# A change to a kernel

A Trainium2 kernel in raw Bass. Each change is traced through the code before it is run; then its result is given, and at the end why.

## The inputs

From the reference program:

~~~python
D_MODEL = 2048
BATCH = 1
SEQ = 256
DEPTH = 1
N_HEADS_ATTN = 8
HEAD_DIM = 128
N_IDX_HEADS = 16
IDX_DIM = 64
TOPK_MAX = 256
Q_BLOCK = 128
N_RET_HEADS = 8
RET_QK_DIM = 128
RET_V_DIM = 256
RET_CHUNK = 128
N_MEM = 256
N_MEM_HEADS = 4
MEM_HEAD_DIM = 256
D_FF = -(-8 * D_MODEL // (3 * 256)) * 256
ROPE_THETA = 10000.0
EPS = 1e-6
N_BRANCHES = 3
A_WIDTH = N_HEADS_ATTN * HEAD_DIM
IDX_Q_WIDTH = N_IDX_HEADS * IDX_DIM
RET_QK_WIDTH = N_RET_HEADS * RET_QK_DIM
RET_V_WIDTH = N_RET_HEADS * RET_V_DIM
MEM_WIDTH = N_MEM_HEADS * MEM_HEAD_DIM
COL_SIZES = (A_WIDTH, A_WIDTH, A_WIDTH, IDX_Q_WIDTH, IDX_DIM, N_IDX_HEADS,
             RET_QK_WIDTH, RET_QK_WIDTH, RET_V_WIDTH, RET_V_WIDTH, MEM_WIDTH, N_BRANCHES * D_MODEL)
COL_SPLITS = tuple(sum(COL_SIZES[:i + 1]) for i in range(len(COL_SIZES) - 1))
IN_COLS = sum(COL_SIZES)
DEPTH_2 = 2
N_A = DEPTH_2 // 2
N_B = DEPTH_2 - N_A
SSM_WIDTH = D_MODEL
SSM_GROUP = 16
SSM_GROUPS = SSM_WIDTH // SSM_GROUP
N_KV = 4
def setup_inputs(seed=0):
    out = dict(first_inputs(seed))
    for name, value in second_inputs(seed + 1).items():
        if name != "x":
            out[name + "_2"] = value
    return out
def setup_inputs(seed=0):
    import zlib
    import numpy as np
    out = dict(_drawn_inputs(seed))
    spreads = {}
    factors = {'g_mem': 6.442,
     'norm_g_2': 8.0,
     'mod_b_2': 8.0,
     'ssm_lam_re_2': 64.0,
     'ssm_lam_im_2': 3.712,
     'ssm_log_step_2': 4.01,
     'ssm_b_re_2': 5.117,
     'ssm_b_im_2': 4.981,
     'ssm_c_re_2': 5.218,
     'ssm_c_im_2': 5.082,
     'ssm_w_glu_2': 3.71,
     'ssm_b_glu_2': 8.0,
     'kv_norm_g_2': 8.0,
     'kv_mod_b_2': 8.0,
     'cmp_pe_2': 8.0,
     'cmp_w1_2': 2.725,
     'cmp_b1_2': 34.723,
     'cmp_b2_2': 64.0,
     'final_norm_g_2': 8.162}
    for name, (base, spread) in spreads.items():
        noise = np.random.default_rng([zlib.crc32(name.encode()), seed]).standard_normal(out[name].shape)
        drawn = base * np.exp(spread * noise) if base else spread * noise
        out[name] = __import__('jax').numpy.asarray(drawn.astype(out[name].dtype))
    for name, factor in factors.items():
        out[name] = (out[name] * factor).astype(out[name].dtype)
    return out
~~~

## The kernel

This version passes the check below. Parts that the changes do not touch are left out, as marked.

~~~python
from contextlib import ExitStack
import concourse.bass as bass
import numpy as np
from concourse import mybir
F32 = mybir.dt.float32
F32R = mybir.dt.float32r
I32 = mybir.dt.int32
ALU = mybir.AluOpType
ACT = mybir.ActivationFunctionType
AX = mybir.AxisListType.X
P = 128
S = 256
D = 2048
# ... lines 14 to 23 left out
N_CMP = (S - CMP_LEN) // CMP_STRIDE + 1
# ... lines 25 to 35 left out
PIECES = ["s5_scale", "s5_shift", "s5_gate", "kv_shift", "kv_scale", "nsa_shift", "nsa_scale", "nsa_gate"]
# ... lines 37 to 105 left out
SSM_CHUNKS, PAIRS = D // P, 4
# ... lines 107 to 118 left out
S5_PAIRS = SSM_CHUNKS * PAIRS
# ... lines 120 to 276 left out
class Steps:
    def __init__(self, eng, sem):
        self.eng, self.sem, self.n, self.i, self.stride = eng, sem, 0, None, 0
    def __call__(self, ins):
        ins.then_inc(self.sem, 1)
# ... lines 282 to 289 left out
def program(nc, A, out, x_kept):
    with ExitStack() as ctx:
        def sb(name, shape):
            return ctx.enter_context(nc.sbuf_tensor(name, shape, F32))
        def sem(name):
            return ctx.enter_context(nc.semaphore(name))
# ... lines 296 to 345 left out
        psum = ctx.enter_context(nc.psum_tensor("psum", [P, 8, CHUNK], F32))
# ... lines 347 to 370 left out
        direct = area(110, 256)[:, 0:32]
# ... lines 372 to 378 left out
        ssm_kept = nc.dram_tensor("ssm_kept", (SSM_CHUNKS, P, 1024), F32, kind="Internal").ap()
        a_wide = nc.dram_tensor("a_wide", (SSM_CHUNKS, P, 256), F32, kind="Internal").ap()
        frac_kept = nc.dram_tensor("frac_kept", (SSM_CHUNKS, P, 512), F32, kind="Internal").ap()
# ... lines 382 to 384 left out
        b_turned = [x.rearrange("p (a n) -> p a n", a=2) for x in (early[:, 1792:2048], area(111, 256))]
# ... lines 386 to 393 left out
        def ssm_w(cc):
            return kept(cc)[:, 512:1024].rearrange("p (k q c) -> p k q c", k=4, q=PAIRS)
# ... lines 396 to 413 left out
        TMP = (4, 5, 6)
# ... lines 415 to 429 left out
        def stream_bank(b):
            return psum[:, b % 4, :]
        def side_bank(n):
            return psum[:, 4 + n % 4, :]
        landed = [sem(f"ring_half{s}_landed") for s in range(2 * RING)]
        units_done, first_tile_done = sem("units_done"), sem("first_tile_done")
        hi_made = sem("hi_made")
        cut_done = sem("cut_done")
        rounded = sem("rounded")
        evacuated = [sem(f"stream_bank{b}_evacuated") for b in range(4)]
        side_done = sem("side_done")
        side_read = [sem(f"side_bank{b}_read") for b in range(4)]
        consts_landed, tables_landed, x_landed = sem("consts_landed"), sem("tables_landed"), sem("x_landed")
        mem_landed = [sem(f"mem_half{h}_landed") for h in range(2)]
        mem_factor = sem("mem_factor")
        decay_landed, rows_landed = sem("decay_landed"), sem("rows_landed")
        norm_squares, norm_mean, norm_root, norm_scaled = (sem("norm_" + n) for n in ("squares", "mean", "root", "scaled"))
        x1_factor = sem("x1_factor")
        roped, idx_added = sem("roped"), sem("idx_added")
        head_max, head_exp, head_prob = sem("head_max"), sem("head_exp"), sem("head_prob")
        ret_var, ret_root, ret_gated = sem("ret_var"), sem("ret_root"), sem("ret_gated")
        res_mean, res_root, res_added = sem("res_mean"), sem("res_root"), sem("res_added")
        act_ready, trig_done, s5_ready = sem("c_act_ready"), sem("trig_done"), sem("s5_ready")
        act_steps, dve_steps, pool_steps = sem("act_steps"), sem("dve_steps"), sem("pool_steps")
        ang_ready, rope_ready = sem("ang_ready"), sem("rope_ready")
        hn_whole = sem("hn_whole")
        mod_gain, gate_kept, gate_landed = sem("mod_gain"), sem("gate_kept"), sem("gate_landed")
# ... lines 457 to 463 stand in the diff
            sem("ssm_" + n) for n in ("in", "prod", "back", "direct", "y"))
        cmp_vblock, v_zero, o_added = sem("cmp_vblock"), sem("v_zero"), sem("o_added")
        out_ready, out_stored = sem("out_ready"), sem("out_stored")
        late_landed, y_hi, y_cut, hn_hi, hn_cut = (sem(n) for n in ("late_landed", "y_hi", "y_cut", "hn_hi", "hn_cut"))
        s5_raw_landed, x_again_landed, final_row_landed = sem("s5_raw_landed"), sem("x_again_landed"), sem("final_row_landed")
        consts_made, res_squares = sem("consts_made"), sem("res_squares")
        few_hi, few_cut = sem("few_hi"), sem("few_cut")
        wide_copied, rope_swapped, cin_made = (sem(n) for n in ("wide_copied", "rope_swapped", "cin_made"))
        ik_copied = sem("ik_copied")
        glu_gate, sel_ready, ssm_gelu, glu_cut = sem("glu_gate"), sem("sel_ready"), sem("ssm_gelu"), sem("glu_cut")
        pos_landed, s5_params, mix_part = sem("pos_landed"), sem("s5_params"), sem("mix_part")
        mem_factors, mem_factor_row = stat[:, 48:48 + TT], work[:, TMP[0], 0:S]
        mem_diagonal = work[:, TMP[1], 0:S].rearrange("p (t s) -> p t s", t=TT)
        p_cmp = work[:, TMP[0], 0:2 * P]
        few_w = {"ngate": (w_ng, 3 * NQ, area(16, 1024), area(20, 1024))}
        few = {"idx_w": early[:, 0:S], "ngate": work[:, TMP[2], 0:S]}
        def ik_parts(of, g, h):
            cols = of[:, g % RING, h * HALF:(h + 1) * HALF].rearrange("p (k n) -> p k n", n=P)
            return cols[:, :, 0:64], cols[:, :, 64:64 + N_IDX]
        def iw_half(h):
            return w_iw[:, h * KT // 2:(h + 1) * KT // 2, :]
        def written(n):
            return side_done, n + 1
        def read(n):
# ... lines 488 to 494 left out
        def emptied(b):
            of, count = EMPTIED[b]
            return evacuated[of], count
# ... lines 498 to 508 left out
        def last_banks(phase):
            return [emptied(B0[phase] + NB[phase] - 1 - i) for i in range(min(4, NB[phase]))]
# ... lines 511 to 521 left out
        def y_bank(cc):
            return B0["ss"] + 4 * (cc + 1) + 2
        def prep_bank(cc):
            return B0["ss"] + 4 * cc + 3
# ... lines 526 to 569 left out
        def _(pe):
# ... lines 571 to 577 left out
            def free_bank(b, i=None, uses=0):
                if b >= 4:
                    pe.wait_ge(*emptied(b - 4))
                return stream_bank(b)
# ... lines 582 to 603 left out
            def wide_unit(phase, u, x):
                b = B0[phase] + u
                for h in range(2):
                    slot = cut_half(phase, u, h)
                    if h == 0:
                        bank = free_bank(b)
# ... lines 610 to 622 left out
            def first_wide_pair(phase, x):
                for h in range(2):
                    slots = [cut_half(phase, u, h) for u in range(2)]
                    if h == 0:
                        banks = [free_bank(B0[phase] + u) for u in range(2)]
# ... lines 628 to 642 left out
            def t_unit(phase, u, x, i=None, per=0, uses=0, own_bank=None):
                b, half = (B0[phase] + u // 2, (u % 2) * S) if own_bank is None else (own_bank, 0)
                for h in range(2):
                    slot = cut_half(phase, u, h, i, per)
                    if h == 0:
                        bank = free_bank(b, i, uses) if half == 0 else stream_bank(b)
# ... lines 649 to 659 left out
            def n_unit(phase, u, x, kg, groups, b, i=None, per=0, uses=0):
                if kg == 0:
                    free_bank(b, i, uses)
                    free_bank(b + 1, i, uses)
                for h in range(2):
                    slot = cut_half(phase, u, h, i, per)
                    for kk in range(h * KG // 2, (h + 1) * KG // 2):
                        for w in operand[phase](kg * KG + kk) if u == kg and phase in operand else []:
                            pe.wait_ge(*w)
                        for t in range(TT):
                            for n, (part, w) in enumerate(((0, hi), (0, ring), (1, hi))):
# ... lines 671 to 673 left out
                                mm = pe.matmul(stream_bank(b + t), r32(x[part][:, kg * KG + kk, t * P:(t + 1) * P]),
# ... lines 675 to 677 left out
            def first_pair(phase, x, b):
                turns = {(0, 1, 1): NORM_X1[2:4], (1, 0, 0): NORM_X1[4:6], (1, 1, 0): NORM_X1[6:]}
                for t in range(TT):
                    bank = free_bank(b + t)
# ... lines 682 to 697 left out
            def last_pair(phase, u, x, groups, b):
                for t in range(TT):
                    for n_unit_, kg in ((u, groups - 2), (u + 1, groups - 1)):
                        for h in range(2):
# ... lines 702 to 705 left out
                            for kk in range(h * KG // 2, (h + 1) * KG // 2):
                                cols = slice(kk * CHUNK, (kk + 1) * CHUNK)
                                for n, (part, w) in enumerate(((0, hi), (0, ring), (1, hi))):
                                    mm = pe.matmul(stream_bank(b + t), r32(x[part][:, kg * KG + kk, t * P:(t + 1) * P]),
# ... lines 710 to 793 left out
            def side(step):
# ... lines 795 to 830 left out
                elif kind in ("idx_w_back", "ngate_back"):
                    m = N_IDX if kind == "idx_w_back" else 3 * NQ
                    bank = free_side(n)
                    pe.wait_ge(*(emptied(B0["ik"]) if kind == "idx_w_back" else read(SIDE[("ngate", 0)])))
# ... lines 835 to 837 left out
                elif kind == "idx":
# ... lines 839 to 845 left out
                    for t in range(TT):
                        for r, bank in enumerate(banks):
                            rows = slice(64 * r, 64 * r + 64)
                            mm = pe.matmul(rows_of(bank, t), iqT[rows, h // 2, t * P:(t + 1) * P],
                                           ikT[rows, r, 0:(t + 1) * P], start=True, stop=True)
# ... lines 851 to 932 left out
                elif kind == "turn_act":
                    part = step[1] // 2 >= FF_GROUPS[0]
                    _, b, made = ffn_place(("ff0", "ff1")[part], 8 * (step[1] // 2 - part * FF_GROUPS[0]))
                    for t in range(TT):
                        pe.wait_ge(*emptied(b + 2 + t))
                    turn_tokens(made, step[1] % 2, n)
                elif kind in ("turn_y", "turn_mix", "turn_o"):
# ... lines 940 to 944 left out
                    else:
                        for t in range(TT):
                            pe.wait_ge(*emptied(B0["mix"] + 4 * (3 * (j // 2) + 2) + 2 + t))
# ... lines 948 to 1000 left out
                elif kind == "cmp_values":
                    g, t = step[1:]
                    a = HEADS[("cmp_logits", g)]
                    bank = free_side(n)
                    pe.wait_ge(*read(SIDE[("cmp_turn", g)]))
                    if g == 0:
                        pe.wait_ge(cmp_vblock, 1)
                    pe.matmul(bank, work[:, probT[a % 2], t * P:(t + 1) * P], v_blocks[:, g, :], start=True,
                              stop=True).then_inc(side_done, 1)
                else:
                    raise ValueError(kind)
            def steps(todo):
                for step in todo:
                    if step[0] == "unit":
                        plain_unit(step[1], step[2])
                    elif step[0] == "norm" and (step[1] == "x1" or step[1] in FIRST.values() and step[2] >= TURNS_BEFORE):
                        continue
                    elif step[0] not in LOCAL:
                        side(step)
            pe.wait_ge(consts_made, CONSTS_MADE)
            pe.wait_ge(consts_landed, 32)
            steps(MIXER)
            steps(MIX + OUT + BEFORE_FFN)
            for part in FFN:
                steps(part)
            def prepare(cc):
                bank = free_bank(prep_bank(cc))
                pe.wait_ge(*kept_landed(cc))
                for part in range(2):
                    mm = pe.transpose(bank[:, 256 + part * P:256 + (part + 1) * P], ssm_b(cc, 1)[:, part, :], ident[:, :])
                mm.then_inc(ssm_prepared, 1)
            def inputs(cc):
                pe.wait_ge(ssm_u_ready, cc + 1)
                pe.wait_ge(*kept_landed(cc))
                if cc:
                    pe.wait_ge(ssm_prod, cc)
                else:
                    for w in last_reads([SIDE[s] for s in BEFORE_S5]):
                        pe.wait_ge(*w)
                for part in range(2):
                    for s, b in enumerate((ssm_b(cc, 0), ssm_b(cc, 1))):
                        for q in range(PAIRS):
                            rows = slice(32 * q, 32 * q + 32)
                            mm = pe.matmul(psum[:, 4 + q, part * HS:(part + 1) * HS], b[rows, part, :],
# ... lines 1045 to 1051 stand in the diff
                        rows = slice(32 * q, 32 * q + 32)
                        mm = pe.matmul(bank[rows, 256:288], b_turned[cc % 2][:, m, rows], ssm_w(cc)[:, m, q, :],
                                       start=(m == 0), stop=(m == 1))
                mm.then_inc(ssm_direct, 1)
            def outputs(cc):
                bank = free_bank(y_bank(cc))
                pe.wait_ge(ssm_back, cc + 1)
                for k in range(2):
# ... lines 1060 to 1066 stand in the diff
                for k in range(2):
                    for q in range(PAIRS):
                        mm = pe.matmul(bank[32 * q:32 * q + 32, 1:HS], ssm_w(cc)[:, 2 + k, q, :],
                                       back_q[0][:, q, k, 0:HS - 1], start=False, stop=(k == 1))
                mm.then_inc(ssm_y, 1)
            prepare(0)
            steps(BEFORE_S5)
            t_unit("su", 0, h3T, own_bank=su_bank(0))
            prepare(1)
            inputs(0)
            direct_terms(0)
            for cc in range(SSM_CHUNKS):
                if cc + 1 < SSM_CHUNKS:
                    t_unit("su", cc + 1, h3T, own_bank=su_bank(cc + 1))
                if cc + 2 < SSM_CHUNKS:
                    prepare(cc + 2)
                t_unit("sz", cc, h3T, own_bank=sz_bank(cc))
                if cc + 1 < SSM_CHUNKS:
                    inputs(cc + 1)
                    direct_terms(cc + 1)
                outputs(cc)
            steps(S5_GLU + S5_OUT)
            steps(NSA)
            steps(NSA_OUT)
        @block.scalar
        def _(act):
            did = Steps(act, act_steps)
            for h in range(2):
                cols = slice(h * (D // 2), (h + 1) * (D // 2))
                for t in range(TT):
                    act.dma_start(mem_in[:, t, cols], A["mem"][t * P:(t + 1) * P, cols]).then_inc(mem_landed[h], 16)
            act.dma_start(cst[:, 128:896], A["cst"][:, 128:896]).then_inc(tables_landed, 16)
            act.dma_start(early[:, 0:512], A["early"]).then_inc(tables_landed, 16)
            def load_root_table():
                did(act.activation(stat[:, 44:45], ones[:, 0:1], ACT.Sqrt))
                did.wait()
            def root(n_norm, t):
                act.wait_ge(norm_mean, TT * n_norm + t + 1)
                act.activation(stat[:, 2 + t:3 + t], stat[:, 2 + t:3 + t], ACT.Sqrt).then_inc(norm_root, 1)
            def squares(tag, src, junk):
                for t in range(TT):
                    if t:
                        act.wait_ge(norm_squares, SQUARES[tag] - 1)
# ... lines 1110 to 1146 left out
            def local(step):
                if step[0] == "hn":
                    act.wait_ge(*read(SIDE[("norm", "x3", 2 * step[1] + 1)]))
                    part = slice(4 * step[1], 4 * step[1] + 4)
                    act.activation(r32(hnT[0][:, part, :]), hnT[1][:, part, :], ACT.Copy).then_inc(hn_hi, 1)
# ... lines 1152 to 1177 left out
                elif step[0] == "few_cut":
# ... lines 1179 to 1181 left out
                    act.activation(r32(top_part[:, 0:KT * m]), w.rearrange("p k n -> p (k n)"), ACT.Copy).then_inc(few_hi, 1)
# ... lines 1183 to 1197 left out
            def copy_bank(phase, b, dst, func=ACT.Copy):
                act.activation(dst, stream_bank(B0[phase] + b), func).then_inc(evacuated[(B0[phase] + b) % 4], 1)
            T_DST = {"mq": mqT, "su": uT, "sz": zT[1], "nq": qT}
            N_DST = {"mv": mv, "av": av, "rv": rv}
            def cut(g, i=None, per=0, halves_=(0, 1)):
                if g >= UNITS or PLAN[g][0] == "mod" or PLAN[g][1] == "cw":
                    return
                for h in halves_:
# ... lines 1206 to 1210 left out
                    if PLAN[g][1] == "ik":
                        own, other = ik_parts(hi, g, h)
                        act.activation(r32(own), ik_parts(ring, g, h)[0], ACT.Copy)
                        act.activation(r32(other), iw_half(h), ACT.Copy).then_inc(hi_made, 1)
                        continue
                    cols = slice(h * HALF, (h + 1) * HALF)
                    act.activation(r32(hi[:, g % RING, cols]), ring[:, g % RING, cols], ACT.Copy).then_inc(hi_made, 1)
# ... lines 1218 to 1224 left out
            def wo_square(c, t):
# ... lines 1226 to 1228 left out
                act.activation(work[:, TMP[0], :], stream_bank(b), ACT.Square,
# ... lines 1230 to 1233 left out
            def last_of_fo1(t):
                act.wait_ge(*emptied(B0["fo1"] + 6 + t))
# ... lines 1236 to 1244 left out
            def wide_copy(phase, pair, dst):
                act.wait_ge(*multiplied(phase, 2 * pair + 1))
                act.activation(two(dst), sides(phase, pair)[1], ACT.Copy).then_inc(wide_copied, 1)
            def swap(phase, pair):
                r = ROPE[("rope", phase, pair)]
                act.wait_ge(*emptied(B0[phase] + 2 * pair))
                act.wait_ge(roped, r)
                if (phase, pair) == ("iq", 0):
                    act.activation(ikT[64:128, 1, :], ikT[0:64, 0, :], ACT.Copy).then_inc(ik_copied, 1)
                half = 32 if phase == "iq" else 64
                for at in range(0, P, half):
                    other = at + half if at // half % 2 == 0 else at - half
                    ins = act.activation(work[at:at + half, TMP[2], :], work[other:other + half, TMP[r % 2], :], ACT.Copy)
                    if at + half < P:
                        did(ins)
                ins.then_inc(rope_swapped, 1)
            def unit(phase, u):
# ... lines 1262 to 1274 left out
                elif phase in T_DST and u % 2:
                    act.wait_ge(*multiplied(phase, u))
                    copy_bank(phase, u // 2, both(T_DST[phase], u // 2), ACT.Silu if phase == "sz" else ACT.Copy)
                elif phase == "ik":
                    act.wait_ge(*multiplied(phase, u))
                    b = B0[phase]
                    did(act.activation(few["idx_w"][0:N_IDX, :], stream_bank(b)[64:64 + N_IDX, 0:S], ACT.Copy))
                    did(act.activation(work[0:64, TMP[0], 0:S], stream_bank(b)[0:64, 0:S], ACT.Copy))
                    did(act.activation(work[0:32, TMP[2], 0:S], stream_bank(b)[32:64, 0:S], ACT.Copy))
                    did.wait()
                    act.activation(work[32:64, TMP[2], 0:S], stream_bank(b)[0:32, 0:S], ACT.Copy).then_inc(evacuated[b % 4], 1)
                elif phase in N_DST and u % 4 == 3:
                    act.wait_ge(*multiplied(phase, u))
                    c = u // 4
                    for t in range(TT):
                        if phase == "mv":
                            act.activation(mv[:, t, c * CHUNK:(c + 1) * CHUNK], stream_bank(B0[phase] + 2 * c + t), ACT.Copy,
                                           scale=mem_factors[:, t:t + 1]).then_inc(evacuated[(B0[phase] + 2 * c + t) % 4], 1)
# ... lines 1293 to 1308 left out
                elif phase == "mix" and u % MIX_HALF + 1 in MIX_GATES:
# ... lines 1310 to 1312 left out
                    for t in range(TT):
                        act.wait_ge(*emptied(b + t + 2 - 8))
                        act.activation(work[:, (m % 2) * 2 + t, :], stream_bank(b + t),
                                       ACT.Sigmoid).then_inc(evacuated[(b + t) % 4], 1)
                elif phase in ("ff0", "ff1") and u % 8 == 3:
# ... lines 1318 to 1321 left out
                    for t in range(TT):
                        act.wait_ge(x1_factor, t + 1)
                        act.activation(made[:, t, :], stream_bank(b + t), ACT.Silu,
                                       scale=stat[:, 4 + t:5 + t]).then_inc(evacuated[(b + t) % 4], 1)
# ... lines 1326 to 1330 left out
                elif phase == "fo1" and (u + 1) % (FF_PARTS[1] // KG) == 0 and u + 1 < FF_PARTS[1]:
                    c = u // (FF_PARTS[1] // KG)
                    for t in range(TT):
                        act.wait_ge(*emptied(B0[phase] + 2 * c + t))
                        square(phase, c, t)
                elif phase == "glu" and u % 2:
                    b = u // 2
                    wide_copy(phase, b, work[:, b % 4, :])
                    act.wait_ge(*emptied(B0["glu"] + u))
                    for c in range(2):
                        ins = act.activation(work[:, b % 4, c * S:(c + 1) * S], work[:, b % 4, c * S:(c + 1) * S],
                                             ACT.Sigmoid, bias=vecs[:, V["b_glu"], 2 * b + c:2 * b + c + 1])
                    ins.then_inc(glu_gate, 1)
# ... lines 1344 to 1363 left out
            def side(step):
                kind, n = step[0], SIDE[step]
                done = side_read[n % 4]
                if kind == "norm":
# ... lines 1368 to 1372 left out
                    if tag == "x1":
                        t, group = X1_TILES[j]
                        for c in range(4):
                            k = 4 * group + c
                            ins = act.activation(r32(dst[0][:, k, t * P:(t + 1) * P]), side_bank(n)[:, c * P:(c + 1) * P], ACT.Identity,
                                                 scale=gain[:, k:k + 1], bias=0.0)
                        ins.then_inc(rounded, 1)
                        return
                    for c in range(2):
                        k = 2 * j + c
                        part = side_bank(n)[:, c * S:(c + 1) * S]
                        if shift is None:
                            ins = act.activation(r32(dst[0][:, k, :]), part, ACT.Identity, scale=gain[:, k:k + 1], bias=0.0)
                        else:
                            ins = act.activation(dst[1][:, k, :], part, ACT.Identity, scale=gain[:, k:k + 1],
                                                 bias=shift[:, k:k + 1])
                    ins.then_inc(rounded, 1)
# ... lines 1390 to 1419 left out
                elif kind.endswith("_turn") and kind != "mod_turn":
# ... lines 1421 to 1425 left out
                    act.activation(work[:, probT[a % 2], 0:width], side_bank(n)[:, 0:width], ACT.Copy).then_inc(done, 1)
                elif kind == "turn_act":
                    act.wait_ge(*written(n))
                    act.activation(r32(act_tiles(actT[0], step[1])), side_bank(n), ACT.Copy).then_inc(rounded, 1)
                elif kind in ("mem_values", "att_values", "turn_y", "turn_mix", "turn_o"):
# ... lines 1431 to 1433 left out
                    if kind == "att_values":
                        act.activation(r32(dst[:, j, :]), side_bank(n)[:, 0:S], ACT.Copy).then_inc(rounded, 1)
                    else:
                        act.activation(r32(both(dst, j)), side_bank(n), ACT.Copy).then_inc(rounded, 1)
# ... lines 1438 to 1442 left out
                elif kind == "mem_row":
                    act.wait_ge(*written(n))
                    act.activation(mem_factor_row, side_bank(n)[:, 0:S], ACT.Copy).then_inc(done, 1)
                elif kind == "mod_sum":
                    act.wait_ge(*written(n))
                    act.activation(sums_of(step[1])[:, 0:CHUNK], side_bank(n), ACT.Copy).then_inc(done, 1)
                elif kind == "s5_rows":
                    act.wait_ge(*written(n))
                    act.activation(aT, side_bank(n)[0:64, 0:2 * P], ACT.Copy).then_inc(done, 1)
# ... lines 1452 to 1460 left out
                elif kind == "ngate":
                    act.wait_ge(*written(n))
                    act.activation(few[kind][0:3 * NQ, :], side_bank(n)[0:3 * NQ, 0:S], ACT.Copy).then_inc(done, 1)
# ... lines 1464 to 1499 left out
            act.wait_ge(raw_kept, 16 * SSM_CHUNKS)
# ... lines 1501 to 1506 left out
            def prepared(cc):
                last = cc == SSM_CHUNKS - 1
                act.wait_ge(ssm_prepared, cc + 1)
                bank = stream_bank(prep_bank(cc))
                did(act.activation(b_turned[cc % 2][:, 0, :], bank[:, 256:384], ACT.Copy))
                act.activation(b_turned[cc % 2][:, 1, :], bank[:, 384:512], ACT.Copy,
                               scale=-1.0).then_inc(evacuated[prep_bank(cc) % 4], 2 if last else 1)
# ... lines 1514 to 1519 left out
                else:
                    act.wait_ge(first_frac, 1)
                source = whole_t if cc else first_frac_t
                did(act.activation(frac_t, source, ACT.Abs))
                did(act.activation(sin_t[cc % 2], source, ACT.Sin, scale=TURN_F))
                did.wait()
            def cosines(cc):
                did(act.activation(cos_t[cc % 2][:, :, 0, :], frac_t, ACT.Sin, scale=-TURN_F, bias=half_pi[:, 0:1]))
                act.activation(cos_t[cc % 2][:, :, 1, :], frac_t, ACT.Sin, scale=TURN_F,
                               bias=minus_half_pi[:, 0:1]).then_inc(ssm_trig, 1)
            def falls(cc):
                if cc:
                    act.wait_ge(ssm_back, cc)
                col = s5[:, S_MAG2, PAIRS * cc:PAIRS * cc + PAIRS].unsqueeze(2).broadcast_to([P, PAIRS, HS - 1])
                act.activation(fall[:, :, 1:HS], col, ACT.Copy).then_inc(ssm_fall, 1)
            def inputs_turned(cc):
                last = cc == SSM_CHUNKS - 1
                b = su_bank(cc)
                act.wait_ge(*multiplied("su", cc))
                if cc >= 2:
                    act.wait_ge(*emptied(y_bank(cc - 2)))
                act.activation(ssm_u[cc % 2], by_parity(stream_bank(b)[:, 0:S]), ACT.Copy).then_inc(ssm_u_ready, 1)
                act.wait_ge(ssm_u_ready, cc + 1)
                act.nop().then_inc(evacuated[b % 4], 2 if last else 1)
# ... lines 1544 to 1551 stand in the diff
                act.activation(part, part, ACT.Gelu_apprx_tanh).then_inc(ssm_gelu, 1)
            act.wait_ge(fracs_kept, 16 * (SSM_CHUNKS - 1))
            load(0)
            steps(FFN[3])
            branch_and_sum(1, "x2", last_of_fo1)
            for j, step in enumerate(BEFORE_S5):
                steps([step])
                if j == 1:
                    load_fracs(1)
                elif j == 3:
                    load(1)
            prepared(0)
            sines(0)
            inputs_turned(0)
            cosines(0)
            cut(POS[("unit", "su", 0)] + LEAD)
            prepared(1)
            load(2)
            keep_gate(0)
            falls(0)
            for cc in range(SSM_CHUNKS):
                if cc + 1 < SSM_CHUNKS:
                    cut(POS[("unit", "su", cc + 1)] + LEAD)
                    if 1 <= cc and cc + 2 < SSM_CHUNKS:
                        act.wait_ge(ssm_y, cc)
                        load(cc + 2)
                direct_block(cc)
                if cc + 1 < SSM_CHUNKS:
                    sines(cc + 1)
                    cosines(cc + 1)
                    inputs_turned(cc + 1)
                if cc + 2 < SSM_CHUNKS:
                    prepared(cc + 2)
                cut(POS[("unit", "sz", cc)] + LEAD)
                if cc + 2 < SSM_CHUNKS:
                    act.wait_ge(ssm_trig, cc + 2)
                    load_fracs(cc + 2)
                act.wait_ge(*multiplied("sz", cc))
                act.activation(zT[1][:, cc, :], stream_bank(sz_bank(cc))[:, 0:S],
                               ACT.Silu).then_inc(evacuated[sz_bank(cc) % 4], 2 if cc == SSM_CHUNKS - 1 else 1)
                if cc + 1 < SSM_CHUNKS:
                    falls(cc + 1)
                if cc in GELU_AT and cc < SSM_CHUNKS - 1:
                    gelus(*GELU_AT[cc])
            act.wait_ge(ssm_y, SSM_CHUNKS)
            act.wait_ge(ssm_gelu, len(GELU_AT) - 1)
            for q in range(4):
                if q == 3:
                    gelus(*GELU_AT[SSM_CHUNKS - 1])
                    act.wait_ge(ssm_gelu, len(GELU_AT))
                act.activation(r32(yT[0][:, 4 * q:4 * q + 4, :]), uT[:, 4 * q:4 * q + 4, :], ACT.Copy).then_inc(y_hi, 1)
            load_gate(0)
            steps(S5_GLU + S5_OUT)
            act.dma_start(early[:, 0:LATE], A["late"]).then_inc(late_landed, 16)
            steps(NSA)
            load_gate(1)
            act.dma_start(final_row, A["final_norm_g"].broadcast_to([P, D])).then_inc(final_row_landed, 16)
            steps(NSA_OUT)
        @block.vector
        def _(dve):
            did = Steps(dve, dve_steps)
            def then(ins):
                did(ins)
# ... lines 1615 to 1641 left out
            def s5_states():
# ... lines 1643 to 1699 left out
                dve.nop().then_inc(s5_params, 1)
# ... lines 1701 to 1750 left out
            def rope(step):
# ... lines 1752 to 1759 left out
                if phase == "ik":
                    dve.wait_ge(*emptied(B0[phase]))
# ... lines 1762 to 1773 left out
            def local(step):
                if step[0] == "x1_root":
                    for t in range(TT):
                        rms_scale("x1", t)
                        dve.nop().then_inc(x1_factor, 1)
# ... lines 1779 to 1812 left out
            def side(step):
                kind, n = step[0], SIDE[step]
                done = side_read[n % 4]
                if kind == "norm":
# ... lines 1817 to 1819 left out
                    if tag == "x1":
                        t, group = X1_TILES[j]
                        for c in range(4):
                            k = 4 * group + c
                            hi_k, lo_k = (x[:, k, t * P:(t + 1) * P] for x in dst)
                            ins = dve.scalar_tensor_tensor(out=r32(lo_k), in0=side_bank(n)[:, c * P:(c + 1) * P],
                                                           scalar=gain[:, k:k + 1], in1=as32(hi_k), op0=ALU.mult, op1=ALU.subtract)
                        ins.then_inc(done, 1)
                        return
                    if shift is None:
                        for c in range(2):
                            k = 2 * j + c
                            part, hi_k, lo_k = side_bank(n)[:, c * S:(c + 1) * S], dst[0][:, k, :], dst[1][:, k, :]
                            ins = dve.scalar_tensor_tensor(out=r32(lo_k), in0=part, scalar=gain[:, k:k + 1], in1=as32(hi_k),
                                                           op0=ALU.mult, op1=ALU.subtract)
                        ins.then_inc(done, 1)
# ... lines 1836 to 1866 left out
                elif kind == "idx":
# ... lines 1868 to 1871 left out
                    for t in range(TT):
                        keys = score[:, t, 0:(t + 1) * P]
                        ins = dve.scalar_tensor_tensor(out=keys, in0=rows_of(work[:, prob[h % 2], :], t),
                                                       scalar=iw[:, t, h:h + 1], in1=keys, op0=ALU.mult, op1=ALU.add)
                    ins.then_inc(idx_added, 1)
# ... lines 1877 to 1933 left out
                elif kind == "cmp_out" and step[1] == 1:
# ... lines 1935 to 1941 left out
                    for h in range(HPG):
                        ins = dve.tensor_copy(v_blocks[32 * h:32 * h + N_CMP, :, h * P:(h + 1) * P], v_tmp[0:N_CMP, :, :])
                    ins.then_inc(cmp_vblock, 1)
# ... lines 1945 to 1965 left out
                elif kind in ("cmp_values", "sel_values", "win_values"):
# ... lines 1967 to 1975 left out
                    for w in (emptied(B0["nz"] + 2 * c), emptied(B0["nz"] + 2 * c + 1)):
# ... lines 1977 to 1996 left out
            def wide_sum(phase, pair, dst):
                dve.wait_ge(wide_copied, WIDE_PAIRS[(phase, pair)] + 1)
                dve.tensor_tensor(two(dst), sides(phase, pair)[0], two(dst),
                                  ALU.add).then_inc(evacuated[(B0[phase] + 2 * pair) % 4], 1)
# ... lines 2001 to 2008 left out
            def mem_keys(pair):
                b = B0["mk"] + pair
                dve.tensor_tensor(two(both(mkT, pair)), two(stream_bank(b)), mem_factor_row.unsqueeze(1).broadcast_to([P, 2, S]),
                                  ALU.mult).then_inc(evacuated[b % 4], 1)
            def unit(phase, u):
# ... lines 2014 to 2027 left out
                elif phase == "kvt" and u % 2 and u < 8:
# ... lines 2029 to 2031 left out
                    dve.wait_ge(*emptied(B0["kvt"] + u - 1))
                    g0 = 2 * (u // 2 % 2)
                    for half in range(2):
                        pe_ = cmp_pe[:, j, half * CMP_STRIDE:(half + 1) * CMP_STRIDE]
                        ins = dve.tensor_tensor(
# ... lines 2037 to 2039 left out
                    ins.then_inc(cin_made, 1)
                elif phase == "rg" and u % 4 == 3:
                    c = u // 4
                    for t in range(TT):
                        dve.wait_ge(*emptied(B0[phase] + 2 * c + t))
# ... lines 2045 to 2053 left out
                elif phase == "mix" and u % MIX_HALF + 1 in MIX_ENDS:
# ... lines 2055 to 2058 left out
                    for t in range(TT):
                        dst = mixed[:, t, c * CHUNK:(c + 1) * CHUNK]
                        gate = work[:, (m % 2) * 2 + t, :]
                        dve.wait_ge(*emptied(b - 2 + t))
                        if br == 0:
                            dve.tensor_tensor(dst, stream_bank(b + t), gate, ALU.mult).then_inc(evacuated[(b + t) % 4], 1)
                        else:
                            dve.tensor_tensor(gate, stream_bank(b + t), gate, ALU.mult).then_inc(mix_part, 1)
                            dve.wait_ge(mix_part, c * 4 + (br - 1) * 2 + t + 1)
                            dve.wait_ge(*emptied(b - 4 + t))
                            dve.tensor_tensor(dst, dst, gate, ALU.add).then_inc(evacuated[(b + t) % 4], 1)
                elif phase in ("ff0", "ff1") and u % 8 == 7:
                    _, b, made = ffn_place(phase, u)
                    dve.wait_ge(*multiplied(phase, u))
                    for t in range(TT):
                        dve.wait_ge(*emptied(b + t))
                        dve.scalar_tensor_tensor(out=made[:, t, :], in0=stream_bank(b + 2 + t), scalar=stat[:, 4 + t:5 + t],
                                                 in1=made[:, t, :], op0=ALU.mult,
                                                 op1=ALU.mult).then_inc(evacuated[(b + 2 + t) % 4], 1)
# ... lines 2078 to 2090 left out
            def cut(g, i=None, per=0, per_hi=0, halves_=(0, 1)):
                if g >= UNITS:
                    return
                if PLAN[g][1] == "cw":
                    dve.wait_ge(cut_done, 2 * g)
                    dve.nop().then_inc(cut_done, 2)
                    return
                for h in halves_:
# ... lines 2099 to 2117 left out
                    if k == 0:
                        ins = dve.tensor_scalar(sums, slot, c_act[:, k:k + 1], None, ALU.mult)
                    else:
                        ins = dve.scalar_tensor_tensor(out=sums, in0=slot, scalar=c_act[:, k:k + 1], in1=sums,
                                                       op0=ALU.mult, op1=ALU.add)
                    ins.then_inc(cut_done, 1)
# ... lines 2124 to 2139 left out
            def times_gain(n, c, t):
# ... lines 2141 to 2143 left out
                if n == 0:
                    b = B0["wo"] + 2 * c + t
                    dve.tensor_tensor(y[:, t, cols], stream_bank(b), row[:, cols], ALU.mult).then_inc(evacuated[b % 4], 1)
                else:
                    did(dve.tensor_tensor(y[:, t, cols], y[:, t, cols], row[:, cols], ALU.mult))
            def both_parts(c, t):
                b = B0["fo1"] + 2 * c + t
                yc = y[:, t, c * CHUNK:(c + 1) * CHUNK]
                dve.wait_ge(*emptied(B0["fo0"] + 2 * c + t))
                dve.tensor_tensor(yc, stream_bank(b), yc, ALU.add).then_inc(evacuated[b % 4], 1)
            def add_branch(n, t):
# ... lines 2155 to 2159 left out
                if n == 0:
                    dve.wait_ge(*emptied(B0["wo"] + 6 + t))
# ... lines 2162 to 2169 left out
            def add_gated(phase, c, t):
# ... lines 2171 to 2180 left out
                dve.tensor_tensor(part, stream_bank(b), gate[:, cols], ALU.mult).then_inc(evacuated[b % 4], 1)
                dve.wait_ge(*emptied(b))
# ... lines 2183 to 2208 left out
            def modulation(row_, gain, scale, n):
                ins = dve.scalar_tensor_tensor(out=gains[:, row_, :], in0=modv[:, PIECES.index(scale), :], scalar=1.0,
                                               in1=vecs[:, V[gain], :], op0=ALU.add, op1=ALU.mult)
                ins.then_inc(mod_gain, 1) if n else did(ins)
            modulation(0, "norm0", "s5_scale", 1)
            for t in range(TT):
                dve.wait_ge(*((first_tile_done, ENDS["fo1"]) if t == 0 else multiplied("fo1", FF_PARTS[1] - 1)))
                both_parts(3, t)
                add_branch(1, t)
            for t in range(TT):
                rms("x2", xr, xn, t)
            def products(cc):
                dve.wait_ge(ssm_in_done, cc + 1)
                dve.wait_ge(ssm_trig, cc + 1)
                if cc:
                    dve.wait_ge(ssm_back, cc)
                drive = psum[:, 4:8, 0:S].rearrange("p q (a c) -> p q a c", a=2)
                did(dve.tensor_tensor(rot[0], drive, cos_t[cc % 2], ALU.mult))
                dve.tensor_tensor(rot[1], drive, sin_t[cc % 2].unsqueeze(2).broadcast_to([P, PAIRS, 2, HS]),
                                  ALU.mult).then_inc(ssm_prod, 1)
            def skip(cc):
                b = y_bank(cc)
                dve.wait_ge(ssm_y, cc + 1)
                ins = dve.scalar_tensor_tensor(out=by_parity(uT[:, cc, :]), in0=ssm_u[cc % 2],
# ... lines 2233 to 2239 stand in the diff
                did(dve.tensor_tensor(im, rot[1][:, :, 0, :], im, ALU.subtract))
            def scan(cc):
                dve.wait_ge(ssm_fall, cc + 1)
                for part in range(2):
                    z = rot_parts[:, part, :]
                    did(dve.tensor_tensor_scan(z, fall.rearrange("p q c -> p (q c)"), z, 0.0, ALU.mult, ALU.add))
            def back(cc):
                did(dve.tensor_tensor(back_q[0], rot[0], cos_t[cc % 2], ALU.mult))
                did(dve.tensor_tensor(back_q[1], rot[0], sin_t[cc % 2].unsqueeze(2).broadcast_to([P, PAIRS, 2, HS]),
                                      ALU.mult))
            def back_sums():
                for part in range(2):
                    x = back_q[0][:, :, part, :]
                    ins = dve.tensor_tensor(x, x, back_q[1][:, :, 1 - part, :], ALU.add)
                    if part == 0:
                        did(ins)
# ... lines 2256 to 2261 stand in the diff
            for cc in range(SSM_CHUNKS):
# ... lines 2263 to 2269 stand in the diff
                    cut(POS[("unit", "su", cc + 1)] + LEAD, halves_=(0,))
                did.wait()
                scan(cc)
                if later:
                    cut(POS[("unit", "su", cc + 1)] + LEAD, halves_=(1,))
                did.wait()
                back(cc)
                cut(POS[("unit", "sz", cc)] + LEAD, halves_=(0,))
# ... lines 2278 to 2284 stand in the diff
                                  ALU.subtract).then_inc(y_cut, 1)
            steps(S5_GLU + S5_OUT)
            for t in range(TT):
                add_gated("so", 3, t)
                rms("x3", xr, xn, t)
            steps(NSA)
            steps(NSA_OUT)
            for t in range(TT):
                add_gated("no", 3, t)
                rms_scale("out", t)
                for half in range(2):
                    z = y_out[:, t, half * (D // 2):(half + 1) * (D // 2)]
                    dve.tensor_scalar(z, z, stat[:, 4 + t:5 + t], None, ALU.mult).then_inc(out_ready, 1)
        @block.gpsimd
        def _(pool):
            did = Steps(pool, pool_steps)
            pool.memset(ones[:, :], 1.0).then_inc(consts_made, 1)
            pool.memset(half_pi[:, :], float(np.pi / 2)).then_inc(consts_made, 1)
            pool.memset(round_up[:, :], ROUND).then_inc(consts_made, 1)
            pool.memset(minus_half_pi[:, :], -float(np.pi / 2)).then_inc(consts_made, 1)
            did(pool.memset(turn_sign, 1.0))
            did.wait()
            for which, start, end in ((0, 0, 64), (1, 0, 32), (1, 64, 96)):
                did(pool.memset(turn_sign[start:end, which:which + 1], -1.0))
                did.wait()
            pool.nop().then_inc(consts_made, 1)
# ... lines 2311 to 2313 left out
            for cc in range(SSM_CHUNKS):
                if cc:
                    pool.wait_ge(raw_kept, 16 * cc)
                for q in range(PAIRS):
                    rows, cols = slice(32 * q, 32 * q + 32), slice(256 * q, 256 * q + 256)
                    pool.dma_start(ssm_raw[rows, 0:256], A["ssm_bc"][cc, rows, cols]).then_inc(raw_landed, 16)
# ... lines 2320 to 2341 left out
            for n, cc in enumerate([*range(1, SSM_CHUNKS), 0]):
# ... lines 2343 to 2366 left out
def kernel(**inputs):
# ... lines 2368 to 2445 left out
    bc = np.zeros((SSM_CHUNKS + 1, P, SSM_COLS), f)
    bmat = bc[:SSM_CHUNKS, :, :SSM_B].reshape(SSM_CHUNKS, PAIRS, 2, 16, PAIRS, 2, 2, 64)
    cmat = np.zeros((SSM_CHUNKS, 2, 64, 2, PAIRS, 2, 16), f)
    for part, name in enumerate(("ssm_b_re_2", "ssm_b_im_2")):
        b = x[name][0].reshape(SSM_CHUNKS, PAIRS, 2, 64, 16)
# ... lines 2451 to 2453 left out
    bc[:SSM_CHUNKS, :, :SSM_B] = bmat.reshape(SSM_CHUNKS, P, SSM_B)
    for part, name in enumerate(("ssm_c_re_2", "ssm_c_im_2")):
        c = x[name][0].reshape(SSM_CHUNKS, PAIRS, 2, 16, 64)
        for g in range(2):
            cmat[:, g, :, part, :, g, :] = c[:, :, g].transpose(0, 3, 1, 2)
    bc[:SSM_CHUNKS, :, SSM_B:] = cmat.reshape(SSM_CHUNKS, P, SSM_C)
# ... lines 2460 to 2473 left out
~~~

## The check

Each version is built for the chip and then run in the instruction-level simulator with its race detector on. The run must end, and the outputs must be finite and agree with the reference within bounds. A version can fail by a data race, a semaphore race, a deadlock, NaN or inf, wrong values, a read of memory that it has not written, or a refusal by the build. The simulator fills memory that was never written with NaN and refuses most reads of bytes that still belong to an earlier tile. The race detector takes semaphore waits and drains, with what follows from them, as order. Queue order serves between TensorE's matmuls and transposes, except in the row-tile case below; on another engine it does not order a compute instruction's write after an earlier compute instruction's read, whatever the distance. It also counts as data races, when nothing orders them, two engines on one PSUM bank and 32-partition quadrant, reads included; two matmuls from different row tiles of one tiling mode into one bank and quadrant; and two Pool instructions in which different Q7 cores both read or both write the same 16 partitions, the cores being counted from each operand's start partition. A wait on an engine's compute instruction covers its earlier compute instructions. Most reads of SBUF or PSUM bytes last written under another tensor's name are refused, padding included.

## Change 1, to the kernel above

~~~diff
--- before.py
+++ after.py
@@ -457,7 +457,7 @@
         ssm_landed = [sem(f"ssm_in{b}_landed") for b in range(3)]
         ssm_prepared, ssm_u_ready = (sem("ssm_" + n) for n in ("prep", "u"))
         a_kept, raw_landed, raw_kept = sem("ssm_a_kept"), sem("ssm_raw_landed"), sem("ssm_raw_kept")
-        ssm_skipped = sem("ssm_skipped")
+        ssm_direct_kept = sem("ssm_direct_kept")
         fracs_kept, first_frac, ssm_frac, ssm_trig, ssm_fall = (
             sem("ssm_" + n) for n in ("fracs_kept", "first_frac", "frac_landed", "trig", "fall"))
         ssm_in_done, ssm_prod, ssm_back, ssm_direct, ssm_y = (
@@ -1045,7 +1045,11 @@
                                            ssm_u[cc % 2][rows, s, :], start=(s == 0), stop=(s == 1))
                 mm.then_inc(ssm_in_done, 1)
             def direct_terms(cc):
-                bank = free_bank(y_bank(cc - 1))
+                if cc:
+                    pe.wait_ge(ssm_direct_kept, cc)
+                else:
+                    free_bank(y_bank(-1))
+                bank = stream_bank(y_bank(cc - 1))
                 pe.wait_ge(*emptied(prep_bank(cc)))
                 for m in range(2):
                     for q in range(PAIRS):
@@ -1060,7 +1064,7 @@
                     for q in range(PAIRS):
                         pe.matmul(bank[32 * q:32 * q + 32, HS:2 * HS], ssm_w(cc)[:, k, q, :], back_q[0][:, q, k, :],
                                   start=(k == 0), stop=(k == 1))
-                pe.wait_ge(*emptied(y_bank(cc - 1)))
+                pe.wait_ge(ssm_direct_kept, cc + 1)
                 for q in range(PAIRS):
                     rows = slice(32 * q, 32 * q + 32)
                     pe.matmul(bank[rows, 0:HS], direct[rows, :], ssm_u[cc % 2][rows, 0, :], start=True, stop=False)
@@ -1544,8 +1548,8 @@
             def direct_block(cc):
                 act.wait_ge(ssm_direct, cc + 1)
                 if cc:
-                    act.wait_ge(ssm_skipped, cc)
-                act.activation(direct, stream_bank(y_bank(cc - 1))[:, 256:288], ACT.Copy).then_inc(evacuated[y_bank(cc - 1) % 4], 1)
+                    act.wait_ge(ssm_y, cc)
+                act.activation(direct, stream_bank(y_bank(cc - 1))[:, 256:288], ACT.Copy).then_inc(ssm_direct_kept, 1)
             def gelus(first, end):
                 act.wait_ge(*emptied(y_bank(end - 1)))
                 part = uT[:, first:end, :].rearrange("p c t -> p (c t)")
@@ -2233,7 +2237,7 @@
                                                scalar=vecs[:, V["d_skip"], cc:cc + 1],
                                                in1=stream_bank(b)[:, 0:S].rearrange("p (s c) -> p s c", s=2),
                                                op0=ALU.mult, op1=ALU.add)
-                return ins
+                ins.then_inc(evacuated[b % 4], 1)
             def rotated(cc):
                 re, im = rot[0][:, :, 0, :], rot[0][:, :, 1, :]
                 did(dve.tensor_tensor(re, re, rot[1][:, :, 1, :], ALU.subtract))
@@ -2256,6 +2260,7 @@
                 return ins
             did(dve.memset(fall[:, :, 0:1], 0.0))
             steps(BEFORE_S5)
+            dve.nop().then_inc(evacuated[y_bank(-1) % 4], 1)
             cut(POS[("unit", "su", 0)] + LEAD)
             modulation(1, "kv_norm", "kv_scale", 0)
             modulation(2, "norm1", "nsa_scale", 1)
@@ -2263,7 +2268,7 @@
                 later = cc + 1 < SSM_CHUNKS
                 products(cc)
                 if cc:
-                    skip(cc - 1).then_inc(ssm_skipped, 1)
+                    skip(cc - 1)
                 dve.wait_ge(ssm_prod, cc + 1)
                 rotated(cc)
                 if later:
@@ -2278,7 +2283,7 @@
                 did.wait()
                 back_sums().then_inc(ssm_back, 1)
                 cut(POS[("unit", "sz", cc)] + LEAD, halves_=(1,))
-            skip(SSM_CHUNKS - 1).then_inc(evacuated[y_bank(SSM_CHUNKS - 1) % 4], 1)
+            skip(SSM_CHUNKS - 1)
             for q in range(4):
                 dve.wait_ge(y_hi, q + 1)
                 dve.tensor_tensor(r32(yT[1][:, 4 * q:4 * q + 4, :]), uT[:, 4 * q:4 * q + 4, :], as32(yT[0][:, 4 * q:4 * q + 4, :]),
~~~

### Trace

1. The hunks, in order.
   - Semaphores: `ssm_skipped` goes, `ssm_direct_kept` arrives.
   - PE `direct_terms(cc)`: `free_bank(y_bank(cc - 1))` stays for cc=0. Otherwise the wait is `ssm_direct_kept >= cc`. It writes PSUM columns 256:288 of the y bank.
   - PE `outputs(cc)`: the wait before reading SBUF `direct` becomes `ssm_direct_kept >= cc+1`.
   - ACT `direct_block(cc)`: the wait `ssm_skipped >= cc` becomes `ssm_y >= cc`. The copy increments `ssm_direct_kept`, no longer `evacuated`.
   - DVE `skip` increments `evacuated` itself on every trip.
   - DVE `nop` after `steps(BEFORE_S5)` increments `evacuated` for `y_bank(-1)`.
   - The loop and tail calls of `skip` lose their own increments.

2. Banks. `y_bank(cc)` is B0["ss"]+4(cc+1)+2, so every cc from -1 to 15 gives one physical bank, called Y here. `prep_bank` is the next bank, (B0["ss"]+3)%4. In Y, columns 0:256 hold the outputs and 256:288 the direct terms, on all four quadrants.

3. Does the count of `evacuated[Y]` still match `EMPTIED`? Before: `direct_block(0..15)` gave 16, the final skip 1, total 17. After: the nop gives 1 and `skip(0..15)` 16, total 17. Emptying of `y_bank(cc)` now means that `skip(cc)` is done. The table itself is not printed, but the increments per virtual bank are unchanged.

4. Could the nop increment come ahead of an older increment on that semaphore? The nop follows `both_parts(3, t)`, `add_branch`, `rms` and BEFORE_S5 on DVE. The preceding use, four virtual banks back, looks like an fo1 bank evacuated by DVE in `both_parts`. The placement of B0["ss"] is left out, so this cannot be settled completely. Nothing printed shows a fault.

5. Can `direct_terms(c)` write Y while `skip(c-2)` reads it? Its own new wait proves `direct_block(c-1)` only. However, `inputs(c)` comes just before on PE and waits `ssm_u_ready >= c+1`. That comes from `inputs_turned(c)`, which for c>=2 waits `emptied(y_bank(c-2))`, now given by `skip(c-2)`. For c=1 there is no skip(-1). The line `act.wait_ge(*emptied(y_bank(cc - 2)))` orders this pair.

6. SBUF `direct`: `direct_block(cc)` overwrites it after `ssm_y >= cc`, so `outputs(cc-1)` has finished reading. `outputs(cc)` reads it after `ssm_direct_kept >= cc+1`. Both directions are ordered.

7. Now `direct_block(cc)` against `skip(cc-1)`, both on bank Y. Take cc=1.
   - ACT: `wait ssm_direct >= 2`, `wait ssm_y >= 1`, then it reads Y columns 256:288 on 128 partitions.
   - DVE: `products(1)`, then `skip(0)` with `wait ssm_y >= 1`, then it reads `stream_bank(b)[:, 0:S]` on 128 partitions.
   
   Formerly `ssm_skipped >= 1` placed the ACT read after the DVE one. Now both are released by the same increment from `outputs(0)`. The columns differ, yet the Trainium skill's page on PSUM says two different engines on one bank and quadrant collide at disjoint columns too, a ScalarE read with a VectorE read included.

8. Is there another path from `skip(0)` to `direct_block(1)`? ACT's waits before `direct_block(1)` are these.
   - `inputs_turned(1)`: unit su 1, with no y wait as cc<2.
   - `falls(1)`: `ssm_back >= 1`, which is `back_sums` of trip 0, ahead of `skip(0)` on DVE.
   - sz 0 multiplied.
   - `ssm_direct >= 2`: `direct_terms(1)`, which waits `ssm_direct_kept >= 1`, and behind `inputs(1)`, from DVE, only `ssm_prod >= 1`.
   - `cut(...)`: lines 1206 to 1210 are left out. The DVE cut of that same unit stands after `skip(0)` and consumes what ACT rounded, so it cannot sensibly be what ACT waits for.
   
   None covers `skip(0)`.

9. The reverse path, from `direct_block(1)` to `skip(0)`: DVE needs `ssm_trig >= 2`, from `cosines(1)` in ACT trip 0, before `direct_block(1)`. It needs `ssm_in_done >= 2` and `ssm_back >= 1`, and also `ssm_y >= 1` from `outputs(0)`, which waits `ssm_direct_kept >= 1` only. None covers `direct_block(1)`. The pair is unordered both ways.

10. Middle trip, cc=8: ACT has waited for `skip(6)` through `inputs_turned(8)`, and `direct_block(8)` meets `skip(7)` after the shared `ssm_y >= 8`. Last trip, cc=15: `direct_block(15)` meets `skip(14)` after `ssm_y >= 15`. `inputs_turned(cc+1)` waits for `skip(cc-1)`, but stands after `direct_block(cc)` on ACT. The gap repeats on 15 trips.

11. `outputs(cc)` writes columns HS:2HS before its `ssm_direct_kept` wait. Its `free_bank(y_bank(cc))` now proves `skip(cc-1)` only, no longer `direct_block(cc)`. For cc<15, `inputs(cc+1)` has waited `ssm_u_ready >= cc+2`, an ACT increment after `direct_block(cc)`, so that is ordered. For cc=15 there is no `inputs(16)`. `ssm_back >= 16` reaches `falls(15)` in ACT trip 14, before `direct_block(15)`. A PE write against an ACT read of Y is thus unordered on the last trip as well.

12. Deadlock? `direct_block(cc)` needs `outputs(cc-1)`, which needs `direct_block(cc-1)`. `inputs_turned(cc+1)` needs `skip(cc-1)`, which needs `products(cc)`, fed by `inputs(cc)` and `cosines(cc)`, both issued earlier. The chain descends in cc, so there is no cycle. `gelus` waits for `skip(end-1)`, the operation that fills its data.

13. Weighing: values would be right in a plain sequential reading, and no wait is unmeetable. The first fault is at cc=1, where ACT and DVE read bank Y with no order between them. The PE write at cc=15 is a later one of the same kind. The forecast is that the race detector reports a PSUM bank conflict.

Verdict before the run: it fails with a data race (chance of passing: 4 in 100).

### Result

The version failed with a data race.

~~~text
PsumBankConflict: PSUM bank conflict (core 0): Activation READ(psum) and the earlier DVE READ(psum) both use PSUM bank 0, partitions 0-31, and nothing orders them: the earlier instruction is DVE instruction #1599 and engine Activation is only synchronized with DVE instructions through #1595.
Prior Instruction I-27054 : DVE TensorScalarPtr wait:S[ssm_y]>=1 out=[dt.float32@arena_high_set:[[16384, 128], [1, 2], [2, 128]]] in=[dt.float32@early_set+1024:[[2560, 128], [1, 256]], dt.float32@cst_set+1024:[[1170, 128], [1, 1]], dt.float32@psum_set:[[4096, 128], [1, 256]]] op0=AluOpType.mult reverse0=False op1=AluOpType.add reverse1=False apply_transpose=False is_tensor_scalar_addr=False is_scalar_tensor_tensor=True is_tensor_tensor_scan=False negate_second_output=False  update:S[stream_bank0_evacuated]++1
Current Instruction I-21850 : ACT Activation wait:S[ssm_y]>=1 out=[dt.float32@arena_high_set+15872:[[16384, 128], [1, 32]]] in=[dt.float32@psum_set+256:[[4096, 128], [1, 32]], 0, 1, 0] func=ActivationFunctionType.Copy  update:S[ssm_direct_kept]++1
~~~

## Trying a fix

Step 7 found it: DVE `skip(0)` and ACT `direct_block(1)`, both released by `ssm_y >= 1`, read bank 0, named for partitions 0-31; Activation knows DVE only through #1595, not #1599. `direct_block` needs that `skip`'s `evacuated` increment. Step 11's cc=15 gap needs `ssm_direct_kept` earlier.

~~~diff
--- before.py
+++ after.py
@@ -1061,9 +1061,9 @@
                 bank = free_bank(y_bank(cc))
                 pe.wait_ge(ssm_back, cc + 1)
+                pe.wait_ge(ssm_direct_kept, cc + 1)
                 for k in range(2):
                     for q in range(PAIRS):
                         pe.matmul(bank[32 * q:32 * q + 32, HS:2 * HS], ssm_w(cc)[:, k, q, :], back_q[0][:, q, k, :],
                                   start=(k == 0), stop=(k == 1))
-                pe.wait_ge(ssm_direct_kept, cc + 1)
                 for q in range(PAIRS):
                     rows = slice(32 * q, 32 * q + 32)
@@ -1549,5 +1549,5 @@
                 act.wait_ge(ssm_direct, cc + 1)
                 if cc:
-                    act.wait_ge(ssm_y, cc)
+                    act.wait_ge(*emptied(y_bank(cc - 1)))
                 act.activation(direct, stream_bank(y_bank(cc - 1))[:, 256:288], ACT.Copy).then_inc(ssm_direct_kept, 1)
             def gelus(first, end):
~~~

`skip(cc-1)` waits for `ssm_y >= cc`, so its increment orders both the bank read and the reuse of `direct`. PE then writes the bank only after `direct_block(cc)`. No count changes. No cycle appears: `skip(cc-1)` needs `products(cc)`, whose `inputs(cc)` and `cosines(cc)` were issued earlier. The remaining risk is the nop's place in the unprinted `EMPTIED` table, likely correct since the count stays 17. A pass is expected. Chance of passing: 90 in 100.

The patched version passed the check.

The run confirms that the patched version has no race left in the simulator; it was not run on a chip. The patch cures the fault, giving up the overlap of the direct copy with the previous `skip`. "PE then writes the bank only after `direct_block(cc)`" holds for `outputs(cc)`; `direct_terms(cc)` writes it before. No run tested the moved wait alone. The nop's place remains a reading of an unprinted table.

## Why change 1 failed

The rule comes from the check and from the Trainium skill's PSUM page: two engines may not use one bank and quadrant at once, even for reads of disjoint columns. The old `act.wait_ge(ssm_skipped, cc)` protected the pair.

A chip can be harmed: that page measured ScalarE and VectorE reads colliding, with status 1004 and mostly wrong data. That these two overlap in time on a chip is not run.

The trace in hindsight. Steps 7 to 9 decided it.

Step 10, "The gap repeats on 15 trips", holds with `gelus` counted in: before the change `emptied(y_bank(end - 1))` needed `direct_block(end)`, so a `gelus` in ACT trip cc of the passing kernel must have end <= cc, and it now covers no skip later than `skip(cc-1)`, while `direct_block(cc+1)` meets `skip(cc)`. Step 8 lists ACT's waits incompletely: it leaves out, among others, `ssm_prepared >= 3` in `prepared(2)`, `ssm_trig >= 2` before `load_fracs(2)` and the `ssm_y >= 1` before `load(3)`, none of which covers `skip(0)`. Its "The DVE cut of that same unit stands after `skip(0)`" fits only the cut for su 2, in trip 1; the DVE cuts for su 1 and sz 0 stand in DVE trip 0, before `skip(0)`. An ACT wait for one of those could not cover `skip(0)` either.

Step 11, "thus unordered on the last trip as well", omits DVE's `cut(POS[("unit", "sz", cc)] + LEAD, halves_=(0,))` before `back_sums()`. It likely waits for an ACT cut issued after `direct_block(15)`, which would order the pair; those lines are left out. The patched version orders the pair by its own wait either way, so its pass does not tell whether the gap was real.

Step 4 rested on an unseen placement, and the patched version passed with the nop where it stood. The message settles the doubt about cc=1 in step 8.

To carry over. When a wait on one reader's completion is replaced by a wait on the producer that also releases that reader, check whether the two readers are on different engines in one PSUM bank and quadrant; disjoint columns do not separate them.
